# A change to a kernel

A Trainium2 kernel in raw Bass. Each change is traced through the code before it is run; then its result is given, and at the end why.

## The inputs

From the reference program:

~~~python
D_MODEL = 1024
BATCH = 1
SEQ = 1024
DEPTH = 1
DEC_BATCH = 8
DEC_SEQ = 4
PAST_LEN = 8192
PAGE_SIZE = 128
N_META = 16
N_BRANCH = 4
N_HEADS = 4
BRANCH_W = D_MODEL // N_BRANCH
HEAD_V = BRANCH_W // N_HEADS
HGRN_DK = HEAD_V
RWKV_N = HEAD_V
GLA_DK = HEAD_V // 2
MLSTM_DK = HEAD_V // 2
RWKV_W_LORA = D_MODEL // 16
RWKV_A_LORA = D_MODEL // 16
RWKV_G_LORA = D_MODEL // 8
RWKV_LN_EPS = 64e-5
GLA_GATE_RANK = 16
GLA_GATE_TAU = 16.0
CONV_W = 4
D_FF = 4 * D_MODEL
CHUNK = 64
EPS = 1e-6
HG_SIZES = (N_HEADS * HGRN_DK, N_HEADS * HGRN_DK, BRANCH_W, BRANCH_W)
RW_SIZES = (BRANCH_W, BRANCH_W, BRANCH_W, RWKV_W_LORA, RWKV_A_LORA, RWKV_G_LORA)
GL_SIZES = (N_HEADS * GLA_DK, N_HEADS * GLA_DK, BRANCH_W, GLA_GATE_RANK, BRANCH_W)
ML_SIZES = (2 * N_HEADS * MLSTM_DK, BRANCH_W, N_HEADS, N_HEADS, BRANCH_W)
RW_W = sum(RW_SIZES)
IN_SIZES = (sum(HG_SIZES), RW_W, sum(GL_SIZES), sum(ML_SIZES), N_BRANCH * D_MODEL)
IN_COLS = sum(IN_SIZES)
~~~

The reference program's inputs, by name, type and shape:

~~~text
x_prompt: float32 [1, 1024, 1024]
x_sample: float32 [8, 4, 1024]
state_hgrn: float32 [1, 8, 4, 64, 64]
state_rwkv: float32 [1, 8, 4, 64, 64]
state_rwkv_shift: float32 [1, 8, 1024]
state_gla: float32 [1, 8, 4, 32, 64]
state_mlstm_c: float32 [1, 8, 4, 32, 64]
state_mlstm_n: float32 [1, 8, 4, 32]
state_mlstm_m: float32 [1, 8, 4]
state_mlstm_conv: float32 [1, 8, 3, 256]
meta_tokens: float32 [16, 1024]
norm_mix: float32 [1, 1024]
norm_mlp: float32 [1, 1024]
norm_final: float32 [1024]
w_in: float32 [1, 1024, 7704]
hgrn_lb: float32 [1, 256]
hgrn_norm: float32 [1, 256]
rwkv_mu: float32 [1, 1024]
rwkv_w0: float32 [1, 256]
rwkv_w_up: float32 [1, 64, 256]
rwkv_a0: float32 [1, 256]
rwkv_a_up: float32 [1, 64, 256]
rwkv_g_up: float32 [1, 128, 256]
rwkv_k_k: float32 [1, 256]
rwkv_k_a: float32 [1, 256]
rwkv_r_k: float32 [1, 256]
rwkv_ln_w: float32 [1, 256]
rwkv_ln_b: float32 [1, 256]
gla_gate_up: float32 [1, 16, 128]
gla_gate_b: float32 [1, 128]
gla_norm: float32 [1, 256]
mlstm_conv_w: float32 [1, 4, 256]
mlstm_conv_b: float32 [1, 256]
mlstm_i_b: float32 [1, 4]
mlstm_f_b: float32 [1, 4]
mlstm_norm: float32 [1, 256]
w_branch: float32 [1, 4, 256, 1024]
w_out: float32 [1, 1024, 1024]
w_up: float32 [1, 1024, 4096]
w_down: float32 [1, 4096, 1024]
~~~

## The kernel

This version passes the check below. Parts that the changes do not touch are left out, as marked.

~~~python
import numpy as np
import concourse.bass as bass
from concourse import mybir
from contextlib import ExitStack
F32 = mybir.dt.float32
U8 = mybir.dt.uint8
ALU = mybir.AluOpType
ACT = mybir.ActivationFunctionType
AX = mybir.AxisListType
D, META, SEQ, NSEQ, DSEQ, FF = 1024, 16, 1024, 8, 4, 4096
P = 128
NP = META + SEQ
NT = NP + NSEQ * DSEQ
GRP = 358
W = 3 * GRP
TILES = NT // P
LASTW = NT - TILES * P
TAIL = NP - TILES * P
SEGS = 1 + NSEQ
KD = D // P
EPS, LN_EPS = 1e-6, 64e-5
DECAY = float(np.exp(-0.5))
HALVES = [1, 2, 4, 8, 16, 32, 64]
LHALVES = [1, 2, 4, 8]
BIG = 1e30
DEPTH = 1
O_HG, O_RW, O_GL, O_ML, O_GATE = 0, 1024, 2048, 2832, 3608
ML_T = [O_ML, O_ML + 128, O_ML + 520, O_ML + 648]
ML_V = [O_ML + 256, O_ML + 384]
GL_T = [O_HG, O_HG + 128, O_HG + 256, O_HG + 384, O_HG + 768, O_HG + 896,
        O_GL, O_GL + 128, O_GL + 528, O_GL + 656]
GL_V = [O_HG + 512, O_HG + 640, O_GL + 256, O_GL + 384]
RW_T = [O_RW + 128 * j for j in range(8)]
SMALL = [(O_GL + 512, 16, 0), (O_ML + 512, 4, 32), (O_ML + 516, 4, 64)]
COLS = {}
# ... lines 36 to 40 left out
NCOLS = sum(n for _, n in COLS.values())
def constants():
# ... lines 43 to 45 left out
    def pair(h):
        return ((s // (2 * h)) == (t // (2 * h))) & (s % (2 * h) < h) & (t % (2 * h) >= h)
    lv = [pair(h) for h in HALVES]
    ll = [pair(h) & same for h in LHALVES]
    f = {
        "eps": np.tile(np.array([[EPS, LN_EPS]]), (P, 1)),
# ... lines 52 to 56 left out
        "keep": np.tile((np.where(np.arange(W) < NP, np.arange(W) % P,
                                  (np.arange(W) - NP) % DSEQ) != 0)[None], (P, 1)),
        "ind_t": np.tile((np.arange(SEGS)[:, None] == seg[None, :LASTW])[None], (P, 1, 1)),
# ... lines 60 to 72 left out
SEMAPHORES = """
    act_step banks_free0 banks_free1 chunk_done0 chunk_done1 chunk_loaded0 chunk_loaded1 consts
    conv_ready dn_ready down0 down1 down_used0 down_used1 dve_step gl_att gl_ds gl_dsu gl_e
    gl_f gl_go gl_kh gl_kt gl_ln gl_o gl_on gl_ot gl_qk gl_qx gl_s gl_sq gl_vx gl_x
    gl_z gl_zz ht_ready mix_ready ml_att ml_bc ml_conv
    ml_copied ml_ds ml_dsu ml_e ml_gbd ml_go ml_if ml_kh ml_kt ml_ln ml_mt ml_o ml_on
    ml_ot ml_pre ml_qx ml_rows ml_s ml_sc ml_silu ml_sq ml_vx ml_x out phase
    rstd ml_ms ml_rs gl_ms gl_rs rw_ms rw_rs select_turn weights_hi hn_ready split0 split1 parts act_sq act_spilled0 act_spilled1 act_back zeroed states_final states_in gl_third gl_dk gl_qe gt_free gt_done gt_sent z0 z1 pz sig mul0 mul1 mix_add rw_copied rw_ds rw_dsu rw_ex rw_ex_used rw_go rw_hs rw_kkr rw_kt rw_kv rw_lev
    rw_lor rw_lora rw_m rw_m1 rw_mix rw_n rw_on rw_ot rw_pre rw_qx rw_r rw_rhs rw_s rw_sq rw_t rw_u
    rw_us rw_vx rw_w rw_wlx rw_y rw_yc shift_ready small sq_ready spilled sq_used wb0 wb1 wb_used0
    wb_used1 wga ws x0 x1 x2 x3 res_back act_hi act_parts act_used xr xr_ready y_out y_ready
""".split()
GL_ATT = [0, 2, 4, 1, 3, 6, 5, 7]
class Steps:
    def __init__(self, eng, sem):
        self.eng, self.sem, self.n, self.i = eng, sem, 0, None
    def did(self, ins):
        ins.then_inc(self.sem, 1)
        self.n += 1
    def settle(self):
        if self.i is None:
            self.eng.wait_ge(self.sem, self.n)
        else:
            self.eng.wait_ge(self.sem, self.i * self.per + self.n)
    def enter(self, i, per):
        self.i, self.per, self.start = i, per, self.n
    def leave(self, times):
        assert self.n - self.start == self.per, (self.n - self.start, self.per)
        self.n, self.i = self.start + self.per * times, None
def build(nc, A, OUT, fcols, ucols, fdim, udim):
    ctx = ExitStack()
    with ctx:
        def sb(name, cols, dt=F32):
            return ctx.enter_context(nc.sbuf_tensor(name, [P, cols], dt))
        def sb_twice(name, cols):
            with nc.sbuf_tensor(name + "_parts", [P, cols], mybir.dt.float32r) as parts:
                pass
            return sb(name, cols), parts
        sems = {name: ctx.enter_context(nc.semaphore(name)) for name in SEMAPHORES}
        def S(name):
            return sems[name]
        (HT, HT_R), (OT, OT_R) = ([x[:, :].rearrange("p (k t) -> p k t", k=KD) for x in sb_twice(name, KD * W)]
                                  for name in ("HT", "OT"))
        CF, CF_R = sb_twice("CF", fdim)
        CU = sb("CU", udim, U8)
        CC = sb("CC", NCOLS)
        WGA = sb("WGA", P)
        RING, RING_R = (x[:, :].rearrange("p (u k c) -> p u k c", u=2, k=8) for x in sb_twice("RING", 2 * 8 * P))
        PSt = ctx.enter_context(nc.psum_tensor("PS", [P, 8 * 512], F32))
        def PS(b, lo=0, hi=512):
            return PSt[:, b * 512 + lo:b * 512 + hi]
        NA = (nc.sbuf_usable_end - nc.sbuf_base) // 4 - 16
        with nc.sbuf_tensor("MIX_parts", [P, KD * W], mybir.dt.float32r) as MIX_R:
            with nc.sbuf_tensor("between", [P, KD * W], F32):
                with nc.sbuf_tensor("HN_parts", [P, KD * W], mybir.dt.float32r) as HNH_R:
                    with nc.sbuf_tensor("ACT_parts", [P, 3 * W], mybir.dt.float32r) as ACT_R:
                        pass
        AR = sb("AR", NA)
        MIX_R, HNH_R = (x[:, :].rearrange("p (k t) -> p k t", k=KD) for x in (MIX_R, HNH_R))
        def const(name, rows=P):
            o, n = fcols[name]
            return CF[0:rows, o:o + n]
        def mask8(name, k, rows=P):
            o, n = ucols[name]
            w = {"lv": P, "lvt": P, "ll": LASTW, "llt": LASTW}[name]
            return CU[0:rows, o + k * w:o + (k + 1) * w]
        def col(name, j=0, rows=P, lo=0):
            o, _ = COLS[name]
            return CC[lo:rows, o + j:o + j + 1]
        ZS = CF[:, fcols["bd_ml"][0]:fcols["bd_ml"][0] + W]
        class Arena:
            def __init__(self, at=0):
                self.at = at
            def take(self, pattern=None, rows=P, **dims):
                n = 1
                for v in dims.values():
                    n *= v
                o = self.at
                self.at += n
                assert self.at <= NA, (self.at, NA)
                x = AR[0:rows, o:o + n]
                if len(dims) > 1:
                    names = " ".join(dims)
                    x = x.rearrange(f"p ({names}) -> p {names}", **dims)
                return x
        EPS_COL = {EPS: slice(0, 1), LN_EPS: slice(1, 2)}
        ident, ones, keep = const("ident"), const("ones"), const("keep")
        bd2 = const("bd_gl")[:, 0:P]
        def cols3(b):
            return PSt[:, b * 512:(b + 3) * 512].rearrange("p (g c) -> p g c", g=3)[:, :, 0:GRP]
        def half(x, h, second):
            names = " ".join("abc"[:len(x.shape) - 2])
            y = x.rearrange(f"p {names} (n t) -> p {names} n t", t=2 * h)
            return y[(slice(None),) * (len(y.shape) - 1) + (slice(h, 2 * h) if second else slice(0, h),)]
        def row3(x):
            return x.rearrange("p (g c) -> p g c", g=3)
        def bc(x, shape):
            return x.to_broadcast(shape)
        a = Arena()
        GA = a.take(c=W)
        KEEPTO = a.at
        a = Arena(KEEPTO)
        XT = a.take(k=KD, t=W)
        SQB = a.take(u=2, t=W)
        RST = a.take(t=W)
        WS = a.take(k=KD, c=68)
        CUF = a.take(c=udim)
        a = Arena(KEEPTO)
        RI, RF, RT, RB, RM, RNG, RG, RSC, RKH = (a.take(rows=4, c=W) for _ in range(9))
        a.at = max(a.at, 0)
        WS_END = KEEPTO + KD * W + 3 * W + KD * 68
        RM0 = a.take(rows=4, c=20)
        FP = a.take(g=2, c=NP + 3 + NSEQ * (DSEQ + 3))
        M4 = a.take(s=4, t=W)
        VA = a.take(t=TILES + 1, h=4, c=65)
        SM = a.take(s=SEGS, c=260)
        EMM = a.take(t=TILES + 1, h=4)
        MC = a.take(s=4, t=P)
        GBD = a.take(rows=4, h=4, t=P)
        GST = a.take(rows=4, t=P)
        MX = a.take(h=4, t=P)
        MQH = a.take(h=4, t=P)
        MATT = a.take(h=4, t=P)
        MKH = a.take(c=P)
        MON = a.take(h=4, c=64)
        MSQ = a.take(h=4, c=64)
        MTMP = a.take(c=260)
        MS = a.take(k=8, h=4)
        MQX = a.take(s=SEGS, t=LASTW)
        MVX = a.take(s=SEGS, c=260)
        MES = a.take(s=SEGS)
        MSL = a.take(n=TILES)
        a = Arena(KEEPTO)
        GQ = a.take(g=3, t=W)
        GK = a.take(g=3, t=W)
        GB0 = a.at
        GB = a.take(g=3, t=W)
        GV = a.take(t=TILES + 1, c=512)
        GX0 = a.at
        GX = a.take(g=3, l=10, t=P)
        GE0 = a.at
        GE = a.take(g=3, l=2, t=P)
        a.at = max(a.at, GE0 + 3 * W)
        GATT = a.take(h=8, t=P)
        GKH = a.take(c=3 * P)
        b = Arena(0)
        GSQ = b.take(h=8, c=64)
        GON = b.take(h=8, c=64)
        GTMP = a.take(c=512)
        GMS = a.take(k=2, h=8)
        SG = a.take(s=SEGS, c=512)
        GES = a.take(g=3, s=SEGS)
        b = Arena(GX0)
        GT = b.take(g=3, t=W)
        GTMPL = Arena(GB0).take(s=SEGS, c=256)
        GXL = Arena(GX0).take(g=3, l=7, t=LASTW)
        b = Arena(GX0 + 3 * 7 * LASTW)
        GVX = b.take(s=SEGS, c=256)
        assert b.at <= GE0
        b = Arena(GE0)
        GL_ = b.take(g=3, t=W)
        b = Arena(GE0)
        GEL = b.take(g=3, l=2, t=LASTW)
        GQX = b.take(g=3, s=SEGS, t=LASTW)
        a = Arena()
        R10 = a.take(s=10, t=W)
        RBV = a.take(g=2, t=W)
        RTMP0 = a.at
        RA = a.take(g=2, t=W)
        RWL = a.take(g=2, t=W)
        RKK = a.take(g=2, t=W)
        RE = a.take(g=2, t=W)
        RX = a.take(g=2, t=W)
        RKP = a.take(g=2, t=W)
        RCS = a.take(g=2, t=TILES)
        REC = a.take(g=2, t=TILES)
        REC2 = a.take(g=2, t=TILES)
        RES = a.take(g=2, s=SEGS)
        SHI = a.take(s=8, q=NSEQ)
        SHO = a.take(s=8, q=SEGS)
        OMK = a.take(g=2)
        RWK = a.take(w=256)
        RGU = a.take(w=256)
        RSTATE = a.take(s=SEGS, c=256)
        RXC = a.take(c=256)
        assert a.at <= NA
        b = Arena(RTMP0)
        RD = b.take(s=8, t=W)
        b = Arena(RTMP0)
        RC = b.take(s=10, t=P)
        RD0 = b.at
        RPB = b.take(h=4, k=2, t=P)
        RPK = b.take(h=4, k=2, t=P)
        RTT = b.take(h=4, t=P)
        RTI = b.take(h=4, t=P)
        RM10 = b.at
        RM1 = b.take(h=4, t=P)
        RKB = b.take(c=512)
        RV = b.take(c=256)
        RRS = b.take(c=256)
        RUS = b.take(c=256)
        RY = b.take(h=4, c=64)
        RMS_ = b.take(k=4, h=4)
        RTM = Arena(b.at).take(c=256)
        RSQ = Arena(RM10).take(h=4, c=64)
        RQX = b.take(k=2, g=2, s=SEGS, t=LASTW)
        RVX = b.take(s=SEGS, c=256)
        RUX = b.take(s=SEGS, c=256)
        RDSL = Arena(RD0).take(s=SEGS, c=P)
        assert b.at <= RTMP0 + 12 * W, b.at - RTMP0 - 12 * W
        a = Arena(0)
        MIX = a.take(k=KD, t=W)
        XR = a.take(k=KD, t=W)
        HNH0 = a.at
        WB = a.take(u=2, k=8, c=P)
        GZ = a.take(u=2, t=W)
        GPR = a.take(u=3, t=W)
# ... lines 290 to 294 left out
        WHI_R = CF_R[:, fcols["bd_gl"][0]:fcols["bd_gl"][0] + 2 * KD * P].rearrange("p (u k c) -> p u k c", u=2, k=KD)
        ACTA = Arena(0).take(k=2 * KD, t=W)
        ACTB = Arena(HNH0).take(k=KD, t=W)
        STG = SQ2
        w0 = fcols["bd_gl"][0] + 2 * KD * P
        AHI_R = [ACT_R[:, 0:W], ACT_R[:, W:2 * W]]
        ALO_R = [ACT_R[:, 2 * W:3 * W], CF_R[:, w0:w0 + W]]
        def act_row(r):
            return ACTA[:, r] if r < 16 else HT[:, r - 16] if r < 24 else ACTB[:, r - 24]
# ... lines 304 to 307 left out
        def barrier(e, k):
            e.drain().then_inc(S("phase"), 1)
            e.wait_ge(S("phase"), 4 * k)
        def pe_chunk(e, u, bank):
            for g in range(3):
                for k in range(KD):
                    last = e.matmul(PS(bank + g, 0, GRP), RING[:, u, k, :], HT[:, k, g * GRP:(g + 1) * GRP],
                                    start=k == 0, stop=k == KD - 1)
            return last
        def pe_pair(e, p, ev):
            for u in range(2):
                e.wait_ge(S(f"chunk_loaded{u}"), (p + 1) * 16)
                e.wait_ge(S(f"banks_free{u}"), ev + 1)
                pe_chunk(e, u, 3 * u).then_inc(S(f"chunk_done{u}"), 1)
        def gate_work(e, n, first_pair, first_tile):
            for u in range(2):
                for g in range(3):
                    c = 3 * u + g
                    if g == 0:
                        e.wait_ge(S(f"chunk_loaded{u}"), (n + first_pair + 1) * 16)
                    e.wait_ge(S("gt_free"), (n + first_tile) * 6 + (c + 1))
                    for k in range(KD):
                        last = e.matmul(PS(6 + c % 2, 0, GRP), RING[:, u, k, :], HT[:, k, g * GRP:(g + 1) * GRP],
                                        start=k == 0, stop=k == KD - 1)
                        if k % 2 and k < KD - 1:
                            yield
                    last.then_inc(S("gt_done"), 1)
                    if g == 2:
                        e.drain().then_inc(S(f"chunk_done{u}"), 1)
                    yield
        def gate_out(e, n, c, first_tile):
            u, g = c // 3, c % 3
            if g == 0:
                e.wait_ge(S("gt_sent"), ((n + first_tile) * 2 + (u + 1)) * 16)
            e.wait_ge(S("gt_done"), (n + first_tile) * 6 + (c + 1))
            e.activation(ZS[:, g * GRP:(g + 1) * GRP], PS(6 + c % 2, 0, GRP), ACT.Copy).then_inc(S("gt_free"), 1)
            if g == 2:
                e.wait_ge(S("gt_free"), (n + first_tile) * 6 + (c + 3))
                e.dma_start(A["gates"][bass.ds(n * 2 + (2 * first_tile + u), 1)].rearrange("o p t -> (o p) t"),
                            ZS).then_inc(S("gt_sent"), 16)
        def steps(work, k):
            for _ in range(k):
                next(work, None)
        def pe_vpair(e, p, ev):
            for u in range(2):
                e.wait_ge(S(f"chunk_loaded{u}"), (p + 1) * 16)
                e.wait_ge(S(f"banks_free{u}"), ev + 1)
                for t in range(TILES + 1):
                    w = P if t < TILES else LASTW
                    o = 3 * u * 512 + t * P
                    for k in range(KD):
                        last = e.matmul(PSt[0:w, o:o + P], HT[:, k, t * P:t * P + w], RING[:, u, k, :],
                                        start=k == 0, stop=k == KD - 1)
                last.then_inc(S(f"chunk_done{u}"), 1)
        def evac(e, u, p, emit, copy_in=None):
            e.wait_ge(S(f"chunk_done{u}"), p + 1)
            emit(3 * u).then_inc(S(f"banks_free{u}"), 1)
        def act_copy(e, out, in_, func=ACT.Copy, **kw):
            return e.activation(out, in_, func, **kw)
        def evac_v(e, u, p, dst, eng_act):
            def emit(b):
                src = PSt[:, b * 512:b * 512 + TILES * P].rearrange("p (t c) -> p t c", t=TILES)
                tail = PSt[0:LASTW, b * 512 + TILES * P:b * 512 + (TILES + 1) * P]
                for t in range(2):
                    o, i = (dst(0), src) if t == 0 else (dst(1), tail)
                    if len(o.shape) - len(i.shape) == 1:
                        i = i.rearrange("p (h c) -> p h c", c=64) if t else i.rearrange("p t (h c) -> p t h c", c=64)
                    if eng_act:
                        last = e.activation(o, i, ACT.Copy)
                    else:
                        last = e.tensor_copy(o, i)
                return last
            evac(e, u, p, emit)
        def rms_pe(e, r, bank=0):
            for k in range(KD):
                e.wait_ge(S("sq_ready"), r * KD + k + 1)
                for g in range(3):
                    last = e.matmul(PS(bank + g, 0, GRP), ones, rms_sq[r][:, k % 2, g * GRP:(g + 1) * GRP],
                                    start=k == 0, stop=k == KD - 1)
                last.then_inc(S("sq_used"), 1)
        def rms_act(e, st, r, rst, src, ready=None, bank=0):
            for k in range(KD):
                if ready is not None:
                    ready(k)
                if k >= 2:
                    e.wait_ge(S("sq_used"), r * KD + k - 1)
                e.activation(rms_sq[r][:, k % 2, :], src[:, k, :], ACT.Square,
                             scale=D ** -0.5).then_inc(S("sq_ready"), 1)
            e.wait_ge(S("sq_used"), (r + 1) * KD)
            rstd(e, st, row3(rst), cols3(bank)).then_inc(S("rstd"), 1)
        def rstd(e, st, out, in_, eps=EPS):
            st.did(e.activation(out, in_, ACT.Ln, bias=const("eps", in_.shape[0])[:, EPS_COL[eps]]))
            st.settle()
            return e.activation(out, out, ACT.Exp, scale=-0.5)
        def exp_ln_table(e):
            e.preload_act_table_set("natural_log_exp_and_others")
        def rms_dve(e, r, rst, src, dst, name, each=None):
            e.wait_ge(S("rstd"), r + 1)
            for k in range(KD):
                ins = e.scalar_tensor_tensor(dst[:, k, :], src[:, k, :], col(name, k), rst, ALU.mult, ALU.mult)
                if each is not None:
                    each(ins)
            return ins
        rms_sq = [SQB, SQ2, SQ3]
        def split_hi(e, hi, x):
            return e.tensor_copy(hi, x)
        def split_lo(e, lo, hi, x):
            return e.tensor_tensor(lo, x, hi.bitcast(F32), ALU.subtract)
        def split_chunk(e, u, p):
            e.wait_ge(S(f"chunk_loaded{u}"), (p + 1) * 16)
            split_hi(e, WHI_R[:, u], RING[:, u]).then_inc(S("weights_hi"), 1)
            e.wait_ge(S("weights_hi"), p * 2 - (2 * P_OUT - u - 1))
            split_lo(e, RING_R[:, u], WHI_R[:, u], RING[:, u]).then_inc(S(f"split{u}"), 1)
        def pe_split_pair(e, p, ev, xhi, xlo, before_second=None):
# ... lines 422 to 434 left out
        P_OUT, P_UP, P_DOWN = 30, 34, 50
        EV_RW = 10
        EV_OUT, EV_UP = 14, 18
# ... lines 438 to 445 left out
            def load(u, p):
                e.dma_start(RING[:, u], A["w_all"][bass.ds(p * 2 + u, 1)].rearrange(
                    "o p k c -> (o p) k c")).then_inc(S(f"chunk_loaded{u}"), 16)
# ... lines 449 to 458 left out
        def pool_program(e):
# ... lines 460 to 464 left out
            e.memset(RM0, 0.0)
            e.memset(FP[:, :, 0:3], 0.0).then_inc(S("zeroed"), 1)
            e.wait_ge(S("zeroed"), 1)
            fdec = FP[:, :, NP + 3:].rearrange("p g (q c) -> p g q c", q=NSEQ)
            for g in range(2):
                e.dma_start(fdec[:, g, :, 0:3], A["conv"][:, g]).then_inc(S("states_in"), 16)
            for h in range(4):
                r = slice(32 * h, 32 * h + 32)
                e.dma_start(SM[r, 1:, h * 65:h * 65 + 64], A["mc"][:, h].rearrange("s k v -> k s v")).then_inc(S("states_in"), 16)
                e.dma_start(SM[r, 1:, h * 65 + 64], A["mn"][:, h].rearrange("s k -> k s")).then_inc(S("states_in"), 16)
            e.dma_start(RM0[:, 12:20], A["mm"].rearrange("s h -> h s")).then_inc(S("states_in"), 16)
            e.wait_ge(S("states_in"), 11 * 16)
            e.wait_ge(S("conv_ready"), 2)
            for g in range(2):
                e.dma_start(OUT["conv_p"][:, g], FP[:, g, NP:NP + 3]).then_inc(S("out"), 16)
                e.dma_start(OUT["conv_s"][:, g], fdec[:, g, :, DSEQ:DSEQ + 3]).then_inc(S("out"), 16)
            e.wait_ge(S("states_final"), 1)
            for h in range(4):
                r = slice(32 * h, 32 * h + 32)
# ... lines 484 to 490 left out
            e.memset(SG, 0.0)
            e.memset(GATT, 0.0).then_inc(S("zeroed"), 1)
            e.wait_ge(S("zeroed"), 2)
            def gl_states(out):
                for h in range(4):
                    r = slice(64 * (h % 2), 64 * (h % 2) + 64)
                    c = (h // 2) * P + (h % 2) * 64
                    q = slice(32 * h, 32 * h + 32)
                    if out:
                        e.dma_start(OUT["hg"][:, h].rearrange("s k v -> k s v"), SG[r, :, c:c + 64]).then_inc(S("out"), 16)
                        e.dma_start(OUT["gl"][:, h].rearrange("s k v -> k s v"), SG[q, :, 256 + 64 * h:320 + 64 * h]).then_inc(S("out"), 16)
                    else:
                        e.dma_start(SG[r, 1:, c:c + 64], A["hg"][:, h].rearrange("s k v -> k s v")).then_inc(S("states_in"), 16)
                        e.dma_start(SG[q, 1:, 256 + 64 * h:320 + 64 * h], A["gl"][:, h].rearrange("s k v -> k s v")).then_inc(S("states_in"), 16)
            gl_states(False)
            e.wait_ge(S("states_final"), 2)
            gl_states(True)
            e.wait_ge(S("out"), 22 * 16)
            barrier(e, 3)
            e.memset(RSTATE, 0.0).then_inc(S("zeroed"), 1)
            e.wait_ge(S("zeroed"), 3)
            e.dma_start(SHI, A["shift"]).then_inc(S("rw_w"), 16)
            e.dma_start(RWK, A["rw_wa"]).then_inc(S("rw_w"), 16)
            e.dma_start(RGU, A["rw_g"]).then_inc(S("rw_w"), 16)
            def rw_states(out):
                for h in range(4):
                    r = slice(64 * (h % 2), 64 * (h % 2) + 64)
                    c = (h // 2) * P + (h % 2) * 64
                    if out:
                        e.dma_start(OUT["rw"][:, h].rearrange("s k v -> k s v"), RSTATE[r, :, c:c + 64]).then_inc(S("out"), 16)
                    else:
                        e.dma_start(RSTATE[r, 1:, c:c + 64], A["rw"][:, h].rearrange("s k v -> k s v")).then_inc(S("states_in"), 16)
            rw_states(False)
            e.wait_ge(S("shift_ready"), 1)
            e.dma_start(OUT["shift"], SHO).then_inc(S("out"), 16)
            e.wait_ge(S("states_final"), 3)
            rw_states(True)
            e.wait_ge(S("out"), 27 * 16)
            barrier(e, 4)
            def wb(j, u):
                e.dma_start(WB[:, u], A["w_br"][bass.ds(j, 1)].rearrange("o p k c -> (o p) k c")).then_inc(S(f"wb{u}"), 16)
            def zrow(r, u):
                e.dma_start(GZ[:, u], A["gates"][bass.ds(r, 1)].rearrange("o p t -> (o p) t")).then_inc(S(f"z{u}"), 16)
            e.wait_ge(S("gt_sent"), (1 + 4 * KD) * 16)
            for u in range(2):
                wb(u, u)
# ... lines 537 to 553 left out
            with e.Fori(0, 4) as i:
                for u in range(2):
                    e.wait_ge(S("act_sq"), i * 2 + (u + 1))
                    e.dma_start(A["acts"][bass.ds(i * 2 + u, 1)].rearrange("o p t -> (o p) t"),
                                STG[:, u]).then_inc(S(f"act_spilled{u}"), 16)
# ... lines 559 to 561 left out
            for k in range(KD):
                e.dma_start(ACTB[:, k, :], A["acts"][k]).then_inc(S("act_back"), 16)
            for k in range(KD):
                e.dma_start(HN2[:, k, :], A["x2"][k]).then_inc(S("res_back"), 16)
        @block.gpsimd
        def _(e):
            with nc.allow_non_contiguous_dma(reason="normalisers and stabilisers: a few hundred values"):
                pool_program(e)
        @block.tensor
        def _(e):
# ... lines 572 to 655 left out
            def gl_tile(n, w, last_tile):
                x, q = (GXL, GEL) if last_tile else (GX, GE)
                halves = LHALVES if last_tile else HALVES
                nl = len(halves) + 1
                v = GV[0:w, TILES] if last_tile else GV[0:w, bass.ds(n, 1)].rearrange("p o c -> p (o c)")
                att = GATT.rearrange("p h t -> p (h t)")[0:w, 0:8 * w]
                gate = gate_work(e, n, P_G1, 0) if not last_tile else iter(())
                steps(gate, 8)
                for l in range(1, nl + 1):
                    if l < nl:
                        e.wait_ge(S("gl_qk"), n * 7 + l)
                    else:
                        e.wait_ge(S("gl_dk"), n + 1)
                    if l >= 3:
                        e.wait_ge(S("gl_att"), n * 8 + l - 2)
                    for a_ in (6, 0, 1, 2, 3, 4, 5, 7):
                        h = GL_ATT[a_]
                        if h < 4:
                            r, g = slice(64 * (h % 2), 64 * (h % 2) + 64), h // 2
                        else:
                            r, g = slice(32 * (h - 4), 32 * (h - 4) + 32), 2
                        m = w if l == nl else w // 2
                        o = (3 * (l % 2) + a_ // 3) * 512 + (a_ % 3) * m
                        if a_ == 7:
                            e.wait_ge(S("gl_third"), n * 8 + l)
                        if l < nl:
                            last = e.matmul(PSt[0:w, o:o + m], x[r, g, l, 0:w], half(x[r, g, l, 0:w], halves[l - 1], True),
                                            start=True, stop=True)
                        else:
                            last = e.matmul(PSt[0:w, o:o + m], x[r, g, nl + 1, 0:w], q[r, g, 1, 0:w], start=True, stop=True)
                        if a_ == 6:
                            last.then_inc(S("gl_third"), 1)
                    last.then_inc(S("gl_s"), 1)
                    steps(gate, 1)
                steps(gate, 1)
                e.wait_ge(S("gl_att"), n * 8 + nl)
                e.wait_ge(S("gl_qe"), n + 1)
                for g in range(3):
                    last = e.transpose(PS(2, g * P, g * P + P)[0:w], x[:, g, nl, 0:w], ident)
                last.then_inc(S("gl_kt"), 1)
                if last_tile:
                    e.wait_ge(S("gl_qx"), 1)
                for h in range(8):
                    ao = GL_ATT.index(h) * w
                    e.matmul(PS(3, h * 64, h * 64 + 64)[0:w], att[:, ao:ao + w], v[:, h * 64:h * 64 + 64],
                             start=h == 0, stop=False, skip_group_check=True)
                for g in range(3):
                    lo, hi = (g * P, g * P + P) if g < 2 else (256, 512)
                    ns = SEGS if last_tile else 1
                    for s in range(ns):
# ... lines 706 to 748 left out
            for kind in range(3):
                for g in range(2):
                    if c >= 2:
                        e.wait_ge(S("rw_lev"), c - 1)
                    for tg in range(3):
                        rows = [slice(0, 64), slice(64, 128), slice(0, 128)][kind]
# ... lines 755 to 759 left out
            for kind in range(2):
                for g in range(2):
                    e.wait_ge(S("rw_lev"), c - 1)
                    e.wait_ge(S("rw_hs"), 2 * kind + g + 1)
                    for tg in range(3):
                        last = e.matmul(PS(3 * (c % 2) + tg, 0, GRP), bd2, RX[:, g, tg * GRP:(tg + 1) * GRP],
                                        start=True, stop=True)
                    last.then_inc(S("rw_lor"), 1)
                    c += 1
            e.wait_ge(S("rw_go"), 1)
            def rw_tile(n, w, last_tile):
                levels = LHALVES if last_tile else HALVES
                gate = gate_work(e, n, P_G2, TILES) if not last_tile else iter(())
                e.wait_ge(S("rw_copied"), n + 1)
                for h in range(4):
                    r, g = slice(64 * (h % 2), 64 * (h % 2) + 64), h // 2
# ... lines 776 to 929 left out
            e.sem_inc(S("gt_free"), 2)
            e.sem_inc(S("gt_sent"), 16)
# ... lines 932 to 934 left out
            def pre_conv(g):
                def emit(b):
                    lo = 2 * GRP
                    e.activation(FP[:, g, 3:3 + lo].rearrange("p (g c) -> p g c", g=2), cols3(b)[:, 0:2], ACT.Copy)
                    e.activation(FP[:, g, 3 + lo:3 + NP], PS(b + 2, 0, NP - lo), ACT.Copy)
                    return e.activation(fdec[:, g, :, 3:3 + DSEQ],
                                        PS(b + 2, NP - lo, NT - lo).rearrange("p (q c) -> p q c", q=NSEQ), ACT.Copy)
                return emit
# ... lines 943 to 1026 left out
                def tile_of(y):
                    return y[:, :, TILES * P:NT] if last_tile else y[:, :, bass.ds(n * P, P)]
# ... lines 1029 to 1033 left out
                e.activation(q[:, :, 1, :], tile_of(GQ), ACT.Copy).then_inc(S("gl_dk"), 1)
# ... lines 1035 to 1148 left out
        def _(e):
# ... lines 1150 to 1157 left out
            e.sem_inc(S("mul0"), 1)
            e.sem_inc(S("mul1"), 1)
# ... lines 1160 to 1171 left out
            def dec(x, k=None):
                x = x[:, NP:NT].rearrange("p (q c) -> p q c", q=NSEQ)
                return x if k is None else x[:, :, k]
# ... lines 1175 to 1185 left out
            def parts(x):
                return (x[:, 0:TILES * P].rearrange("p (n t) -> p n t", t=P),
                        x[:, TILES * P:NP].rearrange("p (n t) -> p n t", n=1),
                        x[:, NP:NT].rearrange("p (n t) -> p n t", t=DSEQ))
# ... lines 1190 to 1226 left out
            def ml_tile(n, w, last_tile):
                def tile_of(x):
                    return x[:, TILES * P:NT] if last_tile else x[:, bass.ds(n * P, P)]
# ... lines 1230 to 1267 left out
                st.settle()
                e.tensor_tensor(m[5], m[4], m[2], ALU.mult).then_inc(S("ml_ms"), 1)
                e.wait_ge(S("ml_rs"), n + 1)
                st.did(e.tensor_tensor(m[7], m[6], m[2], ALU.mult))
                st.settle()
                e.tensor_tensor(MON[0:w], o[:, :, 0:64], bc(m[7].unsqueeze(2), [w, 4, 64]), ALU.mult).then_inc(S("ml_on"), 1)
                bdm = const("bd_ml")
                if last_tile:
# ... lines 1276 to 1286 left out
                    st.settle()
                    e.tensor_tensor(SM, SM, MVX, ALU.add).then_inc(S("states_final"), 1)
                else:
                    e.wait_ge(S("ml_ds"), n + 1)
# ... lines 1291 to 1322 left out
            st.settle()
            e.wait_ge(S("zeroed"), 2)
            e.wait_ge(S("states_in"), (11 + 8) * 16)
            e.sem_inc(S("gl_go"), 1)
            def gl_tile(n, w, last_tile):
# ... lines 1328 to 1330 left out
                def tile_of(y):
                    i = (slice(None),) * (len(y.shape) - 1)
                    return y[i + (slice(TILES * P, NT),)] if last_tile else y[i + (bass.ds(n * P, P),)]
# ... lines 1334 to 1347 left out
                else:
                    ins = e.tensor_tensor(x[:, :, nl, :], bc(b[:, :, P - 1:P], b.shape), b, ALU.subtract)
                ins.then_inc(S("gl_x"), 1)
                qt, kt = tile_of(GQ), tile_of(GK)
                e.wait_ge(S("gl_e"), 2 * n + 1)
                for l, h in enumerate(halves):
                    for y, second in ((kt, False), (qt, True)):
                        o = half(x[:, :, l + 1, :], h, second)
                        ins = e.tensor_tensor(o, o, half(y, h, second), ALU.mult)
                    ins.then_inc(S("gl_qk"), 1)
                e.wait_ge(S("gl_e"), 2 * n + 2)
                st.did(e.tensor_tensor(q[:, :, 0, :], x[:, :, 0, :], qt, ALU.mult))
                if last_tile:
                    st.settle()
                    e.tensor_copy(GES[:, :, 0], x[:, :, 0, TAIL - 1])
                    st.did(e.tensor_copy(GES[:, :, 1:], x[:, :, 0, TAIL:w].rearrange("p g (q c) -> p g q c", c=DSEQ)[:, :, :, DSEQ - 1]))
# ... lines 1364 to 1366 left out
                    ins.then_inc(S("gl_qx"), 1)
                e.tensor_tensor(x[:, :, nl, :], x[:, :, nl, :], kt, ALU.mult).then_inc(S("gl_qe"), 1)
                att = GATT.rearrange("p h t -> p (h t)")[0:w, 0:8 * w].rearrange("p (h t) -> p h t", h=8)
                if last_tile:
                    st.did(e.memset(att, 0.0))
                    st.settle()
                for l in range(1, nl + 1):
                    if l >= 2:
                        e.wait_ge(S("gl_att"), n * 8 + l - 1)
                    e.wait_ge(S("gl_s"), n * 8 + l)
                    ps = PSt[0:w, 3 * (l % 2) * 512:3 * (l % 2 + 1) * 512].rearrange("p (b c) -> p b c", b=3)
                    m = mask8("ll" if last_tile else "lv", l - 1, w)
                    e.sem_inc(S("select_turn"), 1)
                    for j in range(3):
                        k = 3 if j < 2 else 2
                        dst = att[:, 3 * j:3 * j + k]
                        if l < nl:
                            h = halves[l - 1]
                            dst, mk = half(dst, h, True), half(m, h, True)
                            src = ps[:, j, 0:k * w // 2].rearrange("p (a n t) -> p a n t", a=k, t=h)
                        else:
                            mk, src = m, ps[:, j, 0:k * w].rearrange("p (a t) -> p a t", a=k)
                        ins = e.copy_predicated(dst, bc(mk.unsqueeze(1), dst.shape), src)
                    ins.then_inc(S("gl_att"), 1)
                e.wait_ge(S("gl_kh"), n + 1) if last_tile else None
                bdm = const("bd_gl")
                if not last_tile:
                    e.wait_ge(S("gl_ds"), n + 1)
                    st.did(e.tensor_tensor(GTMP, PS(4), bdm, ALU.mult))
# ... lines 1396 to 1400 left out
                e.wait_ge(S("gl_sq"), n + 1)
                e.tensor_reduce(GMS[0:w, 0], GSQ[0:w], AX.X, ALU.add).then_inc(S("gl_ms"), 1)
                e.wait_ge(S("gl_rs"), n + 1)
                o = PS(3).rearrange("p (h c) -> p h c", h=8)[0:w]
                e.tensor_tensor(GON[0:w], o, bc(GMS[0:w, 1].unsqueeze(2), [w, 8, 64]), ALU.mult).then_inc(S("gl_on"), 1)
                if last_tile:
                    for g in range(3):
# ... lines 1408 to 1430 left out
                        else:
                            ins.then_inc(S("states_final"), 1)
                e.wait_ge(S("gl_ot"), n + 1)
                for j in range(4):
# ... lines 1435 to 1465 left out
            for g in range(2):
                ins = e.tensor_scalar(RKK[:, g], z[:, 2 + g], col("rwkv_k_k", g), None, ALU.mult)
            ins.then_inc(S("rw_kkr"), 1)
            st.did(e.tensor_scalar(OMK, CC[:, COLS["rwkv_k_a"][0]:COLS["rwkv_k_a"][0] + 2], -1.0, 1.0, ALU.mult, ALU.add))
            e.wait_ge(S("rw_lev"), 6)
            st.settle()
            for g in range(2):
                st.did(e.tensor_scalar(RKP[:, g], RA[:, g], col("rwkv_k_a", g), OMK[:, g:g + 1], ALU.mult, ALU.add))
            st.settle()
            st.did(e.tensor_tensor(RKP, RKP, z[:, 2:4], ALU.mult))
            e.wait_ge(S("rw_lev"), 8)
            st.did(e.tensor_scalar(RE, RE, 1e-12, None, ALU.max))
            st.settle()
# ... lines 1479 to 1482 left out
            for g in range(2):
                e.scalar_tensor_tensor(RX[:, g], z[:, g], col("rwkv_r_k", g), RKP[:, g], ALU.mult, ALU.mult).then_inc(S("rw_hs"), 1)
            for g in range(2):
                e.wait_ge(S("rw_lor"), 9 + g)
# ... lines 1487 to 1506 left out
            e.tensor_tensor(R10[:, 2:4], z[:, 0:2], RE, ALU.mult).then_inc(S("rw_ex_used"), 1)
# ... lines 1508 to 1511 left out
            e.tensor_tensor(R10[:, 6:8], RA, RE, ALU.mult).then_inc(S("rw_ex_used"), 1)
# ... lines 1513 to 1517 left out
            e.sem_inc(S("rw_go"), 1)
# ... lines 1519 to 1521 left out
                def tile_of(y):
                    return y[:, TILES * P:NT] if last_tile else y[:, bass.ds(n * P, P)]
                def v4(x, k=4):
                    return x[0:w].rearrange("p (h t) -> p h t", h=k)
# ... lines 1526 to 1540 left out
                e.sem_inc(S("select_turn"), 1)
# ... lines 1542 to 1568 left out
                        e.sem_inc(S("select_turn"), 1)
# ... lines 1570 to 1593 left out
                            e.sem_inc(S("rw_dsu"), 1)
# ... lines 1595 to 1613 left out
                e.tensor_reduce(r[2], RSQ[0:w], AX.X, ALU.add).then_inc(S("rw_ms"), 1)
# ... lines 1615 to 1647 left out
                        e.tensor_tensor(mix, mix, GPR[:, br - 1], ALU.add).then_inc(S("mix_add"), 1)
# ... lines 1649 to 1655 left out
            def residual(i, u):
                e.wait_ge(S(f"chunk_done{u}"), i + P_OUT + 1)
                xr = row3(XR[:, bass.ds(i * 2 + u, 1), :].rearrange("p o t -> p (o t)"))
                e.tensor_tensor(xr, cols3(3 * u), xr, ALU.add).then_inc(S("xr_ready"), 1)
                e.wait_ge(S("xr_ready"), i * 2 + (u + 1))
                e.sem_inc(S(f"banks_free{u}"), 1)
# ... lines 1662 to 1667 left out
                    e.tensor_scalar(hn, x, CC[:, bass.ds(k + c0, 1)], None, ALU.mult).then_inc(S("parts"), 1)
# ... lines 1669 to 1674 left out
            def relu(i, u, dst):
                e.wait_ge(S(f"chunk_done{u}"), i + (P_UP + 1))
                e.scalar_tensor_tensor(row3(dst), cols3(3 * u), 0.0, row3(RST2), ALU.max, ALU.mult).then_inc(S(f"banks_free{u}"), 1)
            def relu_rows(lo, n, base):
                with e.Fori(0, n) as i:
                    for u in range(2):
                        relu(i + lo, u, base[:, bass.ds(i * 2 + u, 1), :].rearrange("p o t -> p (o t)"))
                        split_chunk(e, u, i + (P_UP + lo + 1))
# ... lines 1683 to 1699 left out
            def add_residual(k, n, v):
                e.wait_ge(S(f"down{v}"), n + 1)
                x = HN2[:, bass.ds(k, 1), :].rearrange("p o t -> p (o t)")
                e.tensor_tensor(row3(x), cols3(3 * v), row3(x), ALU.add).then_inc(S("dn_ready"), 1)
                e.wait_ge(S("dn_ready"), k + 1)
                e.sem_inc(S(f"down_used{v}"), 1)
            def down_parts(jj, first, last):
                for r in range(FF // P):
                    e.wait_ge(S("act_hi"), jj * 32 + (r + 1))
                    if r == 24:
                        e.wait_ge(S("act_back"), 8 * 16)
                    split_lo(e, ALO_R[r % 2], AHI_R[r % 2], act_row(r)).then_inc(S("act_parts"), 1)
                    if r == 0 and not first:
                        for v in range(2):
                            add_residual(jj * 2 + (v - 2), jj - 1, v)
                    if r % 4 == 3 and not (r < 7 and first) and not (r == 31 and last):
                        q = r // 4 + 1
                        split_chunk(e, q % 2, jj * 4 + (P_DOWN + q // 2))
# ... lines 1718 to 1725 left out
def kernel(**inputs):
    import concourse.bacc as bacc
    from concourse.bass_utils import run_bass_kernel_spmd
    I = {k: np.asarray(v) for k, v in inputs.items()}
    assert I["hgrn_lb"].shape[0] == DEPTH == 1
    f32 = np.float32
    def chunk(w, c):
        return w[:, c:c + P].reshape(KD, P, P).transpose(1, 0, 2)
# ... lines 1734 to 1755 left out
    def pack(parts):
        at, where = 0, {}
        for k, v in parts.items():
            where[k] = (at, v.shape[1])
            at += v.shape[1]
        return np.concatenate(list(parts.values()), 1), where
# ... lines 1762 to 1783 left out
    for name, a in arrays.items():
        a = np.ascontiguousarray(a)
        feeds[f"in_{name}"] = a
        A[name] = nc.dram_tensor(f"in_{name}", a.shape, mybir.dt.from_np(a.dtype), kind="ExternalInput").ap()
    for name, shape in outs.items():
        OUT[name] = nc.dram_tensor(f"out_{name}", shape, F32, kind="ExternalOutput").ap()
    A["acts"] = nc.dram_tensor("acts", (KD, P, W), F32, kind="Internal").ap()
    A["gates"] = nc.dram_tensor("gates", (32, P, W), F32, kind="Internal").ap()
    A["x2"] = nc.dram_tensor("residual", (KD, P, W), F32, kind="Internal").ap()
    build(nc, A, OUT, fcols, ucols, cfa.shape[1], cua.shape[1])
    R = run_bass_kernel_spmd(nc, [feeds], core_ids=[0]).results[0]
# ... lines 1795 to 1800 left out
    def both(a):
        return a[None, 0:1], a[None, 1:]
# ... lines 1803 to 1808 left out
~~~

## The check

Each version is built for the chip and then run in the instruction-level simulator with its race detector on. The run must end, and the outputs must be finite and agree with the reference within bounds. A version can fail by a data race, a semaphore race, a deadlock, NaN or inf, wrong values, a read of memory that it has not written, or a refusal by the build. The simulator fills memory that was never written with NaN and refuses most reads of bytes that still belong to an earlier tile.

## Change 1, to the kernel above

~~~diff
--- before.py
+++ after.py
@@ -77,12 +77,12 @@
     gl_z gl_zz ht_ready mix_ready ml_att ml_bc ml_conv
     ml_copied ml_ds ml_dsu ml_e ml_gbd ml_go ml_if ml_kh ml_kt ml_ln ml_mt ml_o ml_on
     ml_ot ml_pre ml_qx ml_rows ml_s ml_sc ml_silu ml_sq ml_vx ml_x out phase
-    rstd ml_ms ml_rs gl_ms gl_rs rw_ms rw_rs select_turn weights_hi hn_ready split0 split1 parts act_sq act_spilled0 act_spilled1 act_back zeroed states_final states_in gl_third gl_dk gl_qe gt_free gt_done gt_sent z0 z1 pz sig mul0 mul1 mix_add rw_copied rw_ds rw_dsu rw_ex rw_ex_used rw_go rw_hs rw_kkr rw_kt rw_kv rw_lev
+    rstd ml_ms ml_rs gl_ms gl_rs rw_ms rw_rs select_turn weights_hi hn_ready split0 split1 parts act_sq act_spilled0 act_spilled1 act_back zeroed states_final states_in gl_qb gl_third gl_dk gl_qe gt_free gt_done gt_sent z0 z1 pz sig mul0 mul1 mix_add rw_copied rw_ds rw_dsu rw_ex rw_ex_used rw_go rw_hs rw_kkr rw_kt rw_kv rw_lev
     rw_lor rw_lora rw_m rw_m1 rw_mix rw_n rw_on rw_ot rw_pre rw_qx rw_r rw_rhs rw_s rw_sq rw_t rw_u
     rw_us rw_vx rw_w rw_wlx rw_y rw_yc shift_ready small sq_ready spilled sq_used wb0 wb1 wb_used0
     wb_used1 wga ws x0 x1 x2 x3 res_back act_hi act_parts act_used xr xr_ready y_out y_ready
 """.split()
-GL_ATT = [0, 2, 4, 1, 3, 6, 5, 7]
+GL_DIAG = {0: (0, 0), 2: (0, 1), 4: (0, 2), 1: (1, 0), 3: (1, 1), 6: (1, 2), 5: (2, 0), 7: (2, 1)}
 class Steps:
     def __init__(self, eng, sem):
         self.eng, self.sem, self.n, self.i = eng, sem, 0, None
@@ -212,6 +212,8 @@
         GX = a.take(g=3, l=10, t=P)
         GE0 = a.at
         GE = a.take(g=3, l=2, t=P)
+        GQC = a.take(l=7, g=3, t=P // 2)
+        GQB = a.take(b=2, c=8 * (P // 2))
         a.at = max(a.at, GE0 + 3 * W)
         GATT = a.take(h=8, t=P)
         GKH = a.take(c=3 * P)
@@ -233,7 +235,7 @@
         GL_ = b.take(g=3, t=W)
         b = Arena(GE0)
         GEL = b.take(g=3, l=2, t=LASTW)
-        GQX = b.take(g=3, s=SEGS, t=LASTW)
+        GQX = Arena(GX0 + 3 * 7 * LASTW).take(g=3, s=SEGS, t=LASTW)
         a = Arena()
         R10 = a.take(s=10, t=W)
         RBV = a.take(g=2, t=W)
@@ -503,6 +505,23 @@
                         e.dma_start(SG[r, 1:, c:c + 64], A["hg"][:, h].rearrange("s k v -> k s v")).then_inc(S("states_in"), 16)
                         e.dma_start(SG[q, 1:, 256 + 64 * h:320 + 64 * h], A["gl"][:, h].rearrange("s k v -> k s v")).then_inc(S("states_in"), 16)
             gl_states(False)
+            def gl_by_head(n, w, halves):
+                m = w // 2
+                heads2, heads4 = const("bd_gl")[:, 0:P:64], const("bd_gl")[:, 2 * P:4 * P:64]
+                for l in range(1, len(halves) + 1):
+                    e.wait_ge(S("gl_qk"), n * 7 + l)
+                    if l > 2:
+                        e.wait_ge(S("gl_s"), n * 8 + (l - 2))
+                    qc, qb = GQC[:, l - 1, :, 0:m], GQB[:, l % 2]
+                    o = qb[:, 0:4 * m].rearrange("p (g h t) -> p g h t", g=2, h=2)
+                    for g in range(2):
+                        e.tensor_tensor(o[:, g], bc(qc[:, g:g + 1], [P, 2, m]), bc(heads2.unsqueeze(2), [P, 2, m]), ALU.mult)
+                    o = qb[:, 4 * m:8 * m].rearrange("p (h t) -> p h t", h=4)
+                    e.tensor_tensor(o, bc(qc[:, 2:3], [P, 4, m]), bc(heads4.unsqueeze(2), [P, 4, m]),
+                                    ALU.mult).then_inc(S("gl_qb"), 1)
+            with e.Fori(0, TILES) as n:
+                gl_by_head(n, P, HALVES)
+            gl_by_head(TILES, LASTW, LHALVES)
             e.wait_ge(S("states_final"), 2)
             gl_states(True)
             e.wait_ge(S("out"), 22 * 16)
@@ -662,29 +681,27 @@
                 gate = gate_work(e, n, P_G1, 0) if not last_tile else iter(())
                 steps(gate, 8)
                 for l in range(1, nl + 1):
+                    if l >= 3:
+                        e.wait_ge(S("gl_att"), n * 8 + l - 2)
                     if l < nl:
-                        e.wait_ge(S("gl_qk"), n * 7 + l)
+                        e.wait_ge(S("gl_qb"), n * 7 + l)
+                        m = w // 2
+                        for g in range(3):
+                            lo, hi = ((0, 2), (2, 4), (4, 8))[g]
+                            last = e.matmul(PS(3 * (l % 2), lo * m, hi * m)[0:w], x[:, g, l, 0:w],
+                                            GQB[:, l % 2, lo * m:hi * m], start=True, stop=True)
                     else:
                         e.wait_ge(S("gl_dk"), n + 1)
-                    if l >= 3:
-                        e.wait_ge(S("gl_att"), n * 8 + l - 2)
-                    for a_ in (6, 0, 1, 2, 3, 4, 5, 7):
-                        h = GL_ATT[a_]
-                        if h < 4:
-                            r, g = slice(64 * (h % 2), 64 * (h % 2) + 64), h // 2
-                        else:
-                            r, g = slice(32 * (h - 4), 32 * (h - 4) + 32), 2
-                        m = w if l == nl else w // 2
-                        o = (3 * (l % 2) + a_ // 3) * 512 + (a_ % 3) * m
-                        if a_ == 7:
-                            e.wait_ge(S("gl_third"), n * 8 + l)
-                        if l < nl:
-                            last = e.matmul(PSt[0:w, o:o + m], x[r, g, l, 0:w], half(x[r, g, l, 0:w], halves[l - 1], True),
-                                            start=True, stop=True)
-                        else:
-                            last = e.matmul(PSt[0:w, o:o + m], x[r, g, nl + 1, 0:w], q[r, g, 1, 0:w], start=True, stop=True)
-                        if a_ == 6:
-                            last.then_inc(S("gl_third"), 1)
+                        for h in (5, 0, 2, 4, 1, 3, 6, 7):
+                            r, g = ((slice(64 * (h % 2), 64 * (h % 2) + 64), h // 2) if h < 4
+                                    else (slice(32 * (h - 4), 32 * (h - 4) + 32), 2))
+                            if h == 7:
+                                e.wait_ge(S("gl_third"), n + 1)
+                            b, c = GL_DIAG[h]
+                            last = e.matmul(PS(3 * (l % 2) + b, c * w, c * w + w)[0:w], x[r, g, nl + 1, 0:w],
+                                            q[r, g, 1, 0:w], start=True, stop=True)
+                            if h == 5:
+                                last.then_inc(S("gl_third"), 1)
                     last.then_inc(S("gl_s"), 1)
                     steps(gate, 1)
                 steps(gate, 1)
@@ -696,7 +713,7 @@
                 if last_tile:
                     e.wait_ge(S("gl_qx"), 1)
                 for h in range(8):
-                    ao = GL_ATT.index(h) * w
+                    ao = h * w
                     e.matmul(PS(3, h * 64, h * 64 + 64)[0:w], att[:, ao:ao + w], v[:, h * 64:h * 64 + 64],
                              start=h == 0, stop=False, skip_group_check=True)
                 for g in range(3):
@@ -1351,10 +1368,10 @@
                 qt, kt = tile_of(GQ), tile_of(GK)
                 e.wait_ge(S("gl_e"), 2 * n + 1)
                 for l, h in enumerate(halves):
-                    for y, second in ((kt, False), (qt, True)):
-                        o = half(x[:, :, l + 1, :], h, second)
-                        ins = e.tensor_tensor(o, o, half(y, h, second), ALU.mult)
-                    ins.then_inc(S("gl_qk"), 1)
+                    o = half(x[:, :, l + 1, :], h, False)
+                    e.tensor_tensor(o, o, half(kt, h, False), ALU.mult)
+                    o = GQC[:, l, :, 0:w // 2].rearrange("p g (n t) -> p g n t", t=h)
+                    e.tensor_tensor(o, half(x[:, :, l + 1, :], h, True), half(qt, h, True), ALU.mult).then_inc(S("gl_qk"), 1)
                 e.wait_ge(S("gl_e"), 2 * n + 2)
                 st.did(e.tensor_tensor(q[:, :, 0, :], x[:, :, 0, :], qt, ALU.mult))
                 if last_tile:
@@ -1374,19 +1391,20 @@
                     if l >= 2:
                         e.wait_ge(S("gl_att"), n * 8 + l - 1)
                     e.wait_ge(S("gl_s"), n * 8 + l)
-                    ps = PSt[0:w, 3 * (l % 2) * 512:3 * (l % 2 + 1) * 512].rearrange("p (b c) -> p b c", b=3)
                     m = mask8("ll" if last_tile else "lv", l - 1, w)
                     e.sem_inc(S("select_turn"), 1)
-                    for j in range(3):
-                        k = 3 if j < 2 else 2
-                        dst = att[:, 3 * j:3 * j + k]
-                        if l < nl:
-                            h = halves[l - 1]
-                            dst, mk = half(dst, h, True), half(m, h, True)
-                            src = ps[:, j, 0:k * w // 2].rearrange("p (a n t) -> p a n t", a=k, t=h)
-                        else:
-                            mk, src = m, ps[:, j, 0:k * w].rearrange("p (a t) -> p a t", a=k)
-                        ins = e.copy_predicated(dst, bc(mk.unsqueeze(1), dst.shape), src)
+                    if l < nl:
+                        h = halves[l - 1]
+                        dst = half(att, h, True)
+                        ins = e.copy_predicated(dst, bc(half(m, h, True).unsqueeze(1), dst.shape),
+                                                PS(3 * (l % 2), 0, 4 * w)[0:w].rearrange("p (a n t) -> p a n t", a=8, t=h))
+                    else:
+                        for heads in (slice(0, 5, 2), slice(1, 4, 2), slice(6, 7), slice(5, 8, 2)):
+                            b, c = GL_DIAG[heads.start]
+                            dst = att[:, heads]
+                            k = dst.shape[1]
+                            ins = e.copy_predicated(dst, bc(m.unsqueeze(1), dst.shape), PS(
+                                3 * (l % 2) + b, c * w, (c + k) * w)[0:w].rearrange("p (a t) -> p a t", a=k))
                     ins.then_inc(S("gl_att"), 1)
                 e.wait_ge(S("gl_kh"), n + 1) if last_tile else None
                 bdm = const("bd_gl")
~~~

### Trace

1. Hunks in order.
 - Semaphore list: adds `gl_qb`. `GL_ATT` is replaced by `GL_DIAG`, a map from head to (bank, column slot).
 - Arena: adds `GQC` (7·3·64) and `GQB` (2·512) after `GE`. `GQX` moves to GX0+1008.
 - Pool: `gl_by_head` in a loop of 8 tiles, then once for the last. It waits on `gl_qk` and `gl_s` and increments `gl_qb`.
 - PE: levels below `nl` are three full-row matmuls into bank 3·(l%2). The diagonal level keeps eight row-sliced matmuls. `gl_third` is now incremented once per tile.
 - PE: `ao = h * w`.
 - DVE: the q product goes into `GQC`, not back into `x`.
 - DVE: selects use head order, one per level and four for the diagonal.

2. Space. NT = 1072, so TILES = 8, LASTW = 48, TAIL = 16. From GE0: GE is 768, GQC 1344 and GQB 1024, which sum to 3136. The next line takes the max with 3W = 3222, so GATT and everything after it stay put. GEL is 288 wide and GQC starts at 768, so they are apart. About 165 semaphores are listed, against the 256 on the core, of which some are reserved.

3. Could `GL_` (GE0, 3W wide) still be live when GQC or GQB is written? GE was already written over its start in tile 0, but GQC reaches further. DVE writes GQC only after `gl_e >= 1`, which follows its own `gl_x` increment and the preparation on that engine. The readers of `GL_` are in left-out lines; `gl_tile` forms its differences from `b` (GB), so `GL_` appears to be finished with.

4. Does the moved GQX collide? It spans GX0+1008 to GX0+2304. GXL ends at 1008, so it is clear. GVX spans 1008 to 3312 and overlaps GQX entirely.
 - PE reads GQX in the output matmuls into PS(3), after `gl_qx`.
 - Printed DVE code then waits `gl_sq >= 9` and `gl_rs >= 9` before `gl_on`. The square of PS(3) needs the finished output, hence finished GQX reads.
 - The `if last_tile: for g in range(3):` block that would fill GVX follows `gl_on`. Its body is left out; its position orders it.
 - Tile 7's GX under GQX was last read by PE before `gl_ot >= 8`, which DVE waited for in tile 7. Closed.

5. Head masks. `bd_gl[:, 0:P:64]` is columns 0 and 64 of the 64-block diagonal, giving rows 0-63 and 64-127. `[:, 2P:4P:64]` is columns 256, 320, 384 and 448. SG keeps GLA head h at rows 32h, column 256+64h, so these select the 32-row heads. Could ZS, 1074 columns from `bd_ml`, overwrite them during gate work? `const("bd_gl")` over its full 512 columns multiplies PS(4) in the same tile loop, so the mask must already survive there. Pool has no wait of its own on the constants, but `gl_qk` comes from DVE after work that depends on them.

6. Pool shapes, w = 128: `qc` is [128,3,64] and `o[:, g]` is [128,2,64]. Operands are [P,1,m] and [P,2,1] broadcast to [P,2,m]; the third op is [P,4,m]. All are fp32 SBUF, and no PSUM is touched. For w = 48, m = 24 and columns 0:192 are used. GQC is sliced 0:24 by both writer and reader, with index `l` zero-based on DVE and `l - 1` on Pool.

7. GQB reuse. Level 3 writes slot 1 after `gl_s >= 8n+1`, when PE has read level 1. Level 7 waits for 8n+5. Levels 1 and 2 have no such wait: the previous users are levels 7 and 6 of tile n-1. Pool waits `gl_qk >= 7n+1`, raised by DVE in tile n after it waited `gl_s >= 8(n-1)+8`. Ordered. The last tile waits `gl_qk` at 57 to 60, the same arithmetic. PE waits `gl_qb >= 7n+l`; Pool gives 7 per full tile and 4 in the last.

8. GQC reuse. DVE rewrites it in tile n+1 after `gl_s` for level 7 of tile n, which followed `gl_qb`, hence Pool's read. The k product in `x` precedes the op that increments `gl_qk` on the in-order DVE. Pool's three ops share one increment on the last. Each Q7 core finishes its share of one before the next, and completion needs all cores, so PE sees all three.

9. Does some wait cycle arise? Pool level l needs `gl_qk` and the `gl_s` of level l-2. PE level l needs `gl_qb` and the `gl_att` of level l-2. DVE selection l needs `gl_s` of level l, and all `gl_qk` increments come before its selections. Every edge goes backward. Pool reaches its loop after issuing state loads and only afterwards waits `states_final`. Gate stepping is unchanged.

10. PE arithmetic. For l = 1 to 7 the products go to columns 0:128, 128:256 and 256:512 of one bank, exactly 2 KiB. Each is its own start and stop group, so a later clearing of bits leaves data intact, as the Trainium skill's PSUM page says. Second-half columns of the stationary now hold bare exponentials, but those output rows have s%2h ≥ h and fail the mask. Rows of other heads meet zeros. Could they be inf, giving NaN? Within a block the decay differences are nonpositive. In the last tile the 16-token tail aligns with level blocks, and decode segments are 4 long, so positive differences stay short; affected pairs are deselected by `ll`.

11. Banks. Off-diagonal levels use bank 3 or 0 only, a subset of the former banks. Diagonal n < 8 has l = 8, banks 0-2; bank 0's last read was level 6, closed by `gl_att >= 8n+6`. The last tile has l = 5 in banks 3-5, after `gl_att >= 67`. Row tiles: bank 0 takes heads 0, 2, 4 (rows from 0), bank 1 heads 1, 3, 6 (rows from 64), and bank 2 head 5 (rows 32) and head 7 (rows 96). The last pair is separated by `gl_third >= n+1`, one increment per tile from head 5. That meets the skill's warning about different row tiles in one bank.

12. Selections. The source is PS 0:4w as [w,8,n,h], and dst is `half(att, h, True)` of the same shape. GQB order is heads 0 to 7, matching `ao = h * w`. Diagonal: slice 0:5:2 reads (0,0) with k=3; 1:4:2 reads (1,0) with k=2; 6:7 reads (1,2) with k=1; 5:8:2 reads (2,0) with k=2. All agree with `GL_DIAG`. No `st.did` count changed, so the `leave` assertion holds.

13. Weighing: no fault was found. The riskiest new access is GQX laid over GVX, closed by `e.wait_ge(S("gl_sq"), n + 1)` ahead of the state block. GQB reuse across tiles is next, closed by the `gl_s` waits behind `gl_qk`. The left-out GVX and `GL_` lines leave some doubt. The forecast is a pass.

Verdict before the run: it passes the check (chance of passing: 86 in 100).

### Result

The version passed the check.

## Why change 1 passed

A near version failed with a data race:

~~~text
PsumBankConflict: PSUM bank conflict (core 0): PE WRITE(PS) and the earlier DVE READ(PS) both use PSUM bank 3, partitions 0-31, and nothing orders them: the earlier instruction is DVE instruction #281 and engine PE is only synchronized with DVE instructions through #270.
Prior Instruction I-4649 : DVE CopyPredicated out=[dt.float32@AR_set+22411:[[29262, 128], [2, 512]]] in=[dt.uint8@CU_set+1:[[2352, 128], [0, 8], [2, 64]], dt.float32@PS_set+1536:[[4096, 128], [1, 512]]]  update:S[gl_att]++1
[cut]
~~~

From that version to this one:

~~~diff
--- before.py
+++ after.py
@@ -682,4 +682,6 @@
                 steps(gate, 8)
                 for l in range(1, nl + 1):
+                    if l >= 3:
+                        e.wait_ge(S("gl_att"), n * 8 + l - 2)
                     if l < nl:
                         e.wait_ge(S("gl_qb"), n * 7 + l)
~~~

The tightest place is PSUM bank 3. `PS(3 * (l % 2), ...)` puts levels 1, 3, 5 and 7 there and levels 2, 4 and 6 in bank 0, and DVE's `copy_predicated` reads each product out. PE may write level 3 only after DVE has read level 1. In this version `e.wait_ge(S("gl_att"), n * 8 + l - 2)` stands before both branches; at l = 3 it asks for 8n+1, which DVE's level 1 select raises.

The near version lacks those two lines. Its only wait there, `gl_qb` at 7n+3, reaches DVE through Pool and `gl_qk`, which DVE raises before any select. The message fits: the prior read starts at `PS_set+1536`, bank 3, and its mask pattern of 8 heads by 64 columns at step 2 is half-width 1, so level 1. After the level 3 product come eight products for levels 4 to 7, two more multiplies, then that select: 270 + 11 = 281. The PE instruction is cut from the message; it is likely a level 3 matmul.

The rule is in the message, and in the Trainium skill's PSUM page: two engines on one bank and quadrant must be ordered. The kernel before the change had the same wait, after the `gl_qk` wait.

On a chip. No chip run of this version is shown, and a pass in the simulator leaves that open.

The trace in hindsight. The forecast was right. Step 9 lists the deciding edge, "PE level l needs `gl_qb` and the `gl_att` of level l-2", but only as a deadlock check. Step 11 applies `gl_att` to the diagonal alone (8n+6 and 67, both correct) and passes over levels 3 to 7 with "a subset of the former banks", which orders nothing. Step 13 names GQX as riskiest.

Step 2 is false: "About 165 semaphores are listed"; the list holds 155 names with `gl_qb`.

Steps 3 and 4 rest partly on left-out lines for `GL_` and `GVX`, step 5 partly on unseen waits for the constants, and step 10 on unseen decay arithmetic. The pass settles these doubts for the simulator run.

To carry over. When a new producer semaphore replaces the one a matmul waited on, check separately that the wait for the reader of the same PSUM bank two levels earlier still stands before every branch that writes it; data being ready says nothing about the bank being free where the increments behind it, as `gl_qk` here, are raised before that read.
